# A change to a kernel

A Trainium2 kernel in raw Bass. Each change is traced through the code before it is run; then its result is given, and at the end why.

## The inputs

From the reference program:

~~~python
D_MODEL = 1024
BATCH = 1
SEQ = 512
DEPTH = 1
N_META = 16
HEAD_DIM = 64
FOX_HEADS = 8
FOX_WIDTH = FOX_HEADS * HEAD_DIM
RWKV_HEADS = 8
RWKV_WIDTH = RWKV_HEADS * HEAD_DIM
DECAY_LORA = 64
AAA_LORA = 64
GATE_LORA = 160
ATTN_BLOCK = 128
PEER_HEADS = 8
PEER_QDIM = 256
N_KEYS = 128
N_EXPERTS = N_KEYS * N_KEYS
PEER_TOPK = 16
PEER_CHUNK = 128
NORM_EPS = 1e-6
RWKV_GN_EPS = 64e-5
MASK_VALUE = -1e30
FOX_COLS = 3 * FOX_WIDTH + FOX_HEADS
RWKV_COLS = 3 * RWKV_WIDTH + DECAY_LORA + AAA_LORA + GATE_LORA
GATE_COLS = 2 * D_MODEL
IN_COLS = FOX_COLS + RWKV_COLS + GATE_COLS
kernel_name = 'fox_rwkv7_peer_hybrid_block'
_drawn_inputs = setup_inputs
def setup_inputs(seed: int = 0) -> dict:
    key = jax.random.key(seed)
    ks = iter(jax.random.split(key, 32))
    L = DEPTH
    def nrm(shape, scale):
        return scale * jax.random.normal(next(ks), shape, jnp.float32)
    def uni(shape, lo, hi):
        return jax.random.uniform(next(ks), shape, jnp.float32, lo, hi)
    return {
        'x': nrm((BATCH, SEQ, D_MODEL), 1.0),
        'meta_tokens': nrm((N_META, D_MODEL), 1.0),
        'norm1_g': 1.0 + nrm((L, D_MODEL), 0.02),
        'w_in': nrm((L, D_MODEL, IN_COLS), D_MODEL ** -0.5),
        'fox_q_norm': 1.0 + nrm((L, FOX_HEADS, HEAD_DIM), 0.02),
        'fox_k_norm': 1.0 + nrm((L, FOX_HEADS, HEAD_DIM), 0.02),
        'fox_f_bias': 4.0 + nrm((L, FOX_HEADS), 0.5),
        'rwkv_mu': uni((L, RWKV_COLS), 0.0, 1.0),
        'rwkv_w0': uni((L, RWKV_WIDTH), -6.0, -1.0),
        'rwkv_w_up': nrm((L, DECAY_LORA, RWKV_WIDTH), 0.1),
        'rwkv_a0': nrm((L, RWKV_WIDTH), 0.1),
        'rwkv_a_up': nrm((L, AAA_LORA, RWKV_WIDTH), 0.5 * AAA_LORA ** -0.5),
        'rwkv_g_up': nrm((L, GATE_LORA, RWKV_WIDTH), GATE_LORA ** -0.5),
        'rwkv_k_k': 0.85 + nrm((L, RWKV_WIDTH), 0.05),
        'rwkv_k_a': 1.0 + nrm((L, RWKV_WIDTH), 0.05),
        'rwkv_r_k': nrm((L, RWKV_HEADS, HEAD_DIM), 0.1),
        'rwkv_ln_g': 1.0 + nrm((L, RWKV_WIDTH), 0.02),
        'rwkv_ln_b': nrm((L, RWKV_WIDTH), 0.02),
        'w_branch_fox': nrm((L, FOX_WIDTH, D_MODEL), FOX_WIDTH ** -0.5),
        'w_branch_rwkv': nrm((L, RWKV_WIDTH, D_MODEL), RWKV_WIDTH ** -0.5),
        'w_out': nrm((L, D_MODEL, D_MODEL), D_MODEL ** -0.5),
        'norm2_g': 1.0 + nrm((L, D_MODEL), 0.02),
        'peer_w_q': nrm((L, D_MODEL, PEER_HEADS * PEER_QDIM), D_MODEL ** -0.5),
        'peer_sub_k1': nrm((L, N_KEYS, PEER_QDIM // 2), (PEER_QDIM // 2) ** -0.5),
        'peer_sub_k2': nrm((L, N_KEYS, PEER_QDIM // 2), (PEER_QDIM // 2) ** -0.5),
        'peer_u': nrm((L, N_EXPERTS, D_MODEL), D_MODEL ** -0.5),
        'peer_v': nrm((L, N_EXPERTS, D_MODEL), 0.5),
    }
def setup_inputs(seed=0):
    import zlib
    import numpy as np
    out = dict(_drawn_inputs(seed))
    spreads = {}
    factors = {'fox_q_norm': 5.257, 'fox_k_norm': 5.183, 'rwkv_ln_g': 2.832, 'rwkv_ln_b': 2.907}
    for name, (base, spread) in spreads.items():
        noise = np.random.default_rng([zlib.crc32(name.encode()), seed]).standard_normal(out[name].shape)
        drawn = base * np.exp(spread * noise) if base else spread * noise
        out[name] = __import__('jax').numpy.asarray(drawn.astype(out[name].dtype))
    for name, factor in factors.items():
        out[name] = (out[name] * factor).astype(out[name].dtype)
    return out
~~~

## The kernel

This version passes the check below. Parts that the changes do not touch are left out, as marked.

~~~python
from contextlib import ExitStack
import numpy as np
import concourse.bass as bass
from concourse import mybir
F32 = mybir.dt.float32
F32R = mybir.dt.float32r
BF16 = mybir.dt.bfloat16
U32 = mybir.dt.uint32
ALU = mybir.AluOpType
ACT = mybir.ActivationFunctionType
AX = mybir.AxisListType
P = 128
# ... lines 13 to 16 left out
T = N_META + SEQ
TH = T // 2
HD = 64
NH = 8
W5 = NH * HD
NP4 = W5 // P
NQ = SEQ // P
CONSTS = ("ident", "blockones", "blockmean", "ones")
# ... lines 25 to 44 left out
TOPK = 16
# ... lines 46 to 60 left out
def norm_and_project(nc, d, keep):
    cols, zT = keep["cols"], keep["zT"]
    with ExitStack() as ctx:
        def sb(name, shape, dt=F32):
            return ctx.enter_context(nc.sbuf_tensor(name, shape, dt))
        def sem(name):
            s = ctx.enter_context(nc.semaphore(name))
            keep["spent"].append(s.num)
            return s
# ... lines 70 to 80 left out
        loaded = sem("loaded")
# ... lines 82 to 106 left out
        def _(sp):
            sp.dma_start(cols[:], d["cols"]).then_inc(loaded, 16)
            sp.dma_start(keep["ones"][:], d["ones"]).then_inc(loaded, 16)
# ... lines 110 to 117 left out
            for name in CONSTS:
                if name != "ones":
                    sp.dma_start(keep[name][:], d[name]).then_inc(loaded, 16)
            sp.wait_ge(loaded, 16 * (1 + len(CONSTS)))
        @block.scalar
        def _(act):
# ... lines 124 to 129 left out
            act.wait_ge(loaded, 32)
# ... lines 131 to 163 left out
                split(n, n)
            dve.wait_ge(rooted, 2)
            def x_low(k):
                dve.wait_ge(x_hi, k + 1)
                nc.vector.tensor_tensor(xl[:, k], sq[:, k], xh[:, k].bitcast(F32), ALU.subtract).then_inc(x_lo, 1)
            for k in range(KD):
                nc.vector.scalar_tensor_tensor(out=sq[:, k], in0=hT[:, k], scalar=cols[:, C_G1 + k:C_G1 + k + 1],
                                               in1=rstd[:], op0=ALU.mult, op1=ALU.mult).then_inc(scaled, 1)
                if k >= 1:
                    x_low(k - 1)
            x_low(KD - 1)
            def evac(n, s):
                dve.wait_ge(z_done, n + 1)
                nc.vector.tensor_copy(zT[:, n, TH:T], ps[:, 2 * s + 1, 0:TH]).then_inc(evac_b, 1)
            evac(0, 0)
            split(2, 2)
            evac(1, 1)
            with dve.Fori(3, 39, 3) as n0:
                for s in range(3):
                    split(n0 + s, s)
                    evac(n0 + (s - 1), (s - 1) % 3)
            for n in range(39, NZ):
                split(n, n % 3)
                evac(n - 1, (n - 1) % 3)
            evac(NZ - 1, (NZ - 1) % 3)
        @block.tensor
        def _(pe):
            pe.wait_ge(loaded, 32)
            for k in range(KD):
                pe.wait_ge(squared, k + 1)
                for half in range(2):
                    mm = nc.tensor.matmul(ps_ms[:, half, 0:TH], keep["ones"][:], sq[:, k, half * TH:(half + 1) * TH],
                                          start=(k == 0), stop=(k == KD - 1))
            mm.then_inc(summed, 1)
            def tile(n, s):
                pe.wait_ge(w_lo, n + 1)
                if isn(n, 3):
                    pe.wait_ge(evac_a, n - 2)
                    pe.wait_ge(evac_b, n - 2)
                for k in range(KD):
                    if isinstance(n, int) and n == 0:
                        pe.wait_ge(x_lo, k + 1)
                    for half in range(2):
                        t = slice(half * TH, (half + 1) * TH)
                        mm = matmul3(nc, ps[:, 2 * s + half, 0:TH], (wh[:, s, k], wl[:, s, k]),
                                     (xh[:, k, t], xl[:, k, t]), k == 0, k == KD - 1)
                mm.then_inc(z_done, 1)
            loop(pe, tile)
class Chain:
    def __init__(self, eng, sem, base=0):
        self.eng, self.sem, self.base, self.n = eng, sem, base, 0
    def __call__(self, instruction):
        self.n += 1
        instruction.then_inc(self.sem, 1)
        self.eng.wait_ge(self.sem, self.base + self.n)
def fox_attention(nc, d, keep):
    zT, cols, yfT = keep["zT"], keep["cols"], keep["yfT"]
    UNITS = [(u // NQ, u % NQ) for u in range(2 * NQ)]
    NU = len(UNITS)
    KQ = HD + 2
    NT = 2 * NP4
    TILES = [(n // 2, n % 2) for n in range(NT)]
    keys = [N_META + P * (i + 1) for i in range(NQ)]
    def pieces(a, b):
        return [(a, b)] if b <= 512 or a >= 512 else [(a, 512), (512, b)]
    def wait(eng, sem, value):
        if not isinstance(value, int) or value > 0:
            eng.wait_ge(sem, value)
    def pairs(eng, pair):
        pair(0)
        with eng.Fori(1, NP4 - 1) as it:
            pair(it)
        pair(NP4 - 1)
    def shifts(it):
        return range(NP4) if not isinstance(it, int) or it < NP4 - 1 else range(NSHIFT % NP4)
    with ExitStack() as ctx:
        def sb(name, shape, dt=F32):
            return ctx.enter_context(nc.sbuf_tensor(name, shape, dt))
        def sem(name):
            s = ctx.enter_context(nc.semaphore(name))
# ... lines 244 to 249 stand in the diff
        rqk = sb("rqk", [P, NP4, T])
        qk = sb("qk", [P, NH, 2, T])
        qcur = sb("qcur", [P, 2, T])
        vtok = sb("vtok", [P, NP4, 5, P])
        vcur = sb("vcur", [P, 5, P])
        pr = sb("pr", [P, 2, T])
        ptS = sb("ptS", [P, 2, 5, P])
        nmx = sb("nmx", [P, 2])
        rsum = sb("rsum", [P, 2])
        rinv = sb("rinv", [P, 2])
        diff = sb("diff", [P, NP4, T])
        def rstd(n):
            return (rqk, diff)[n // NP4][:, n % NP4]
        s_ps = ctx.enter_context(nc.psum_tensor("s_ps", [P, 2, 1024], F32))
        pt_ps = ctx.enter_context(nc.psum_tensor("pt_ps", [P, 1024], F32))
# ... lines 265 to 274 stand in the diff
            sp.dma_start(mask[:], d["mask"]).then_inc(loaded, 16)
            sp.wait_ge(rows_made, 2)
            for h in range(NH):
                sp.dma_start(qk[HD:HD + 1, h, 0], cum[h:h + 1]).then_inc(gate_rows, 16)
                sp.dma_start(qk[HD + 1:HD + 2, h, 1], ncum[h:h + 1]).then_inc(gate_rows, 16)
# ... lines 280 to 285 stand in the diff
            def pair(it):
                wait(pool, scores, it * NU)
                nc.gpsimd.tensor_copy(qcur[0:KQ], qk[0:KQ, bass.ds(it * 2, 2), 0]).then_inc(q_copied, 1)
                wait(pool, pv_done, it * NU)
                nc.gpsimd.tensor_copy(vcur[:, 0:4], vtok[:, it, 0:4]).then_inc(v_copied, 1)
                nc.gpsimd.tensor_copy(vcur[0:16, 4], vtok[0:16, it, 4]).then_inc(v_copied, 1)
                wait(pool, shifted, it * NP4)
                for i in shifts(it):
                    z = zT[:, it * NP4 + (ZR + i)]
                    nc.gpsimd.tensor_tensor(diff[:, i, 0:1], keep["eps"][:, 3:4], z[:, 0:1],
                                            ALU.subtract).then_inc(diffed, 1)
                    nc.gpsimd.tensor_tensor(diff[:, i, 1:T], z[:, 0:T - 1], z[:, 1:T], ALU.subtract).then_inc(diffed, 1)
            pairs(pool, pair)
        @block.scalar
        def _(act):
            act.wait_ge(steps, 1)
            link = Chain(act, act_steps)
            link(nc.scalar.activation(fg[:, 1], fg[:, 0], ACT.Abs))
            link(nc.scalar.activation(fg[:, 1], fg[:, 1], ACT.Exp, scale=-1.0))
            link(nc.scalar.activation(fg[:, 2], fg[:, 1], ACT.Ln, bias=1.0))
            def square(n):
                m, j = TILES[n]
                if n >= 2:
                    act.wait_ge(summed, n - 1)
                nc.scalar.activation(sqk[:, n % 2], zT[:, (ZQ, ZK)[j] + m], ACT.Square).then_inc(squares, 1)
            square(0)
            for n, (m, j) in enumerate(TILES):
                if n + 1 < NT:
                    square(n + 1)
                act.wait_ge(summed, n + 1)
                nc.scalar.activation(rstd(n), s_ps[:, n % 2].rearrange("p (a b) -> p a b", a=2)[:, :, 0:TH], ACT.Ln,
                                     bias=keep["eps"][:, 1 - j:2 - j], scale=(1.0, 1.0 / HD)[j]).then_inc(roots, 1)
            for n in range(NT):
                act.wait_ge(roots, NT + n)
                nc.scalar.activation(rstd(n), rstd(n), ACT.Exp, scale=-0.5).then_inc(roots, 1)
            for m in range(NP4):
                act.wait_ge(v_turned, m + 1)
                nc.scalar.copy(vtok[:, m, 0:4], pt_ps[:, 0:512]).then_inc(v_ready, 1)
                nc.scalar.copy(vtok[0:16, m, 4], pt_ps[0:16, 512:640]).then_inc(v_ready, 1)
            def pair(it):
                def exp(u):
                    n, b = keys[UNITS[u][1]], u % 2
                    act.wait_ge(maxed, it * NU + u + 1)
                    wait(act, turned, it * NU + (u - 1))
                    wait(act, normed, it * NU + (u - 1))
                    nc.scalar.activation(pr[:, b, 0:n], s_ps[:, b, 0:n], ACT.Exp, bias=nmx[:, b:b + 1],
                                         scale=1.0, accum_out=rsum[:, b:b + 1]).then_inc(expd, 1)
                def pt_out(u):
                    i, b = UNITS[u][1], u % 2
                    act.wait_ge(turned, it * NU + u + 1)
                    wait(act, pv_done, it * NU + (u - 1))
                    nc.scalar.copy(ptS[:, b, 0:i + 1], pt_ps[:, 0:P * (i + 1)]).then_inc(pt_ready, 1)
                    nc.scalar.copy(ptS[0:16, b, i + 1], pt_ps[0:16, 512:640]).then_inc(pt_ready, 1)
                exp(0)
                for u in range(NU):
                    if u + 1 < NU:
                        exp(u + 1)
                    pt_out(u)
            pairs(act, pair)
        @block.vector
        def _(dve):
            link = Chain(dve, steps)
            link(nc.vector.tensor_scalar(fg[:, 0], zT[0:NH, ZFG], cols[0:NH, C_FB:C_FB + 1], None, ALU.add))
            link(nc.vector.tensor_scalar(fg[:, 3], fg[:, 0], 0.0, None, ALU.min))
            dve.wait_ge(act_steps, 3)
            link(nc.vector.tensor_tensor(fg[:, 3], fg[:, 3], fg[:, 2], ALU.subtract))
            link(nc.vector.memset(fg[:, 2], 0.0))
            link(nc.vector.tensor_tensor_scan(cum, fg[:, 3], fg[:, 2], 0.0, ALU.add, ALU.add))
            nc.vector.tensor_scalar(ncum, cum, -1.0, None, ALU.mult).then_inc(rows_made, 1)
            for n, (m, j) in enumerate(TILES):
                dve.wait_ge(roots, NT + n + 1)
                for e in range(2):
                    r, c0 = slice(e * HD, e * HD + HD), (C_QN, C_KN)[j] + m
                    nc.vector.scalar_tensor_tensor(out=qk[0:HD, 2 * m + e, j], in0=zT[r, (ZQ, ZK)[j] + m],
                                                   scalar=cols[r, c0:c0 + 1], in1=rstd(n)[r], op0=ALU.mult,
                                                   op1=ALU.mult).then_inc(qk_ready, 1)
            prepared = link.n
            def values_out(it):
                dve.wait_ge(pv_done, it * NU + NU)
                nc.vector.tensor_copy(yfT[:, it], pv_ps[:]).then_inc(y_out, 1)
            def pair(it):
                link = Chain(dve, steps, it * NU + prepared)
                def row_max(u):
                    n, b = keys[UNITS[u][1]], u % 2
                    dve.wait_ge(scores, it * NU + u + 1)
                    nc.vector.reduce_max(nmx[:, b:b + 1], s_ps[:, b, 0:n], AX.X, negate=True).then_inc(maxed, 1)
                def norm(u):
                    n, b = keys[UNITS[u][1]], u % 2
                    dve.wait_ge(expd, it * NU + u + 1)
                    link(nc.vector.reciprocal(rinv[:, b:b + 1], rsum[:, b:b + 1]))
                    nc.vector.tensor_scalar(pr[:, b, 0:n], pr[:, b, 0:n], rinv[:, b:b + 1], None,
                                            ALU.mult).then_inc(normed, 1)
                def shift(i):
                    dve.wait_ge(diffed, it * 2 * NP4 + 2 * i + 2)
                    nc.vector.scalar_tensor_tensor(out=zT[:, it * NP4 + (ZR + i)], in0=diff[:, i],
                                                   scalar=cols[:, bass.ds(it * NP4 + (C_MU + i), 1)],
                                                   in1=zT[:, it * NP4 + (ZR + i)], op0=ALU.mult,
                                                   op1=ALU.add).then_inc(shifted, 1)
                row_max(0)
                for u in range(NU):
                    if u + 1 < NU:
                        row_max(u + 1)
                    norm(u)
                    if u % 2 and u // 2 in shifts(it):
                        shift(u // 2)
                    if u == 0 and not (isinstance(it, int) and it == 0):
                        values_out(it - 1)
            pairs(dve, pair)
            values_out(NP4 - 1)
        @block.tensor
        def _(pe):
            for n in range(NT):
                pe.wait_ge(squares, n + 1)
                if n >= 2:
                    pe.wait_ge(roots, n - 1)
                for half in range(2):
                    mm = nc.tensor.matmul(s_ps[:, n % 2, half * 512:half * 512 + TH], keep["blockones"][:],
                                          sqk[:, n % 2, half * TH:half * TH + TH], start=True, stop=True)
                mm.then_inc(summed, 1)
            for m in range(NP4):
                if m >= 1:
                    pe.wait_ge(v_ready, 2 * m)
                for j in range(4):
                    nc.tensor.transpose(pt_ps[:, j * P:j * P + P], zT[:, ZV + m, j * P:j * P + P], keep["ident"][:])
                nc.tensor.transpose(pt_ps[0:16, 512:640], zT[:, ZV + m, 512:T], keep["ident"][:]).then_inc(v_turned, 1)
            def score(it, u):
                (e, i), b = UNITS[u], u % 2
                n, q0 = keys[i], N_META + P * i
                if u == 0:
                    pe.wait_ge(q_copied, it + 1)
                wait(pe, expd, it * NU + (u - 1))
                for x, y in pieces(0, n):
                    x0 = max(x, n - P)
                    kt = qk[0:KQ, it * 2 + e, 1]
# ... lines 420 to 426 stand in the diff
                def turn(u):
                    i, b = UNITS[u][1], u % 2
                    pe.wait_ge(normed, it * NU + u + 1)
                    wait(pe, pt_ready, it * 2 * NU + 2 * u)
                    for j in range(i + 1):
                        nc.tensor.transpose(pt_ps[:, j * P:j * P + P], pr[:, b, j * P:j * P + P], keep["ident"][:])
                    nc.tensor.transpose(pt_ps[0:16, 512:640], pr[:, b, (i + 1) * P:(i + 1) * P + 16],
                                        keep["ident"][:]).then_inc(turned, 1)
                def values(u):
                    (e, i), b = UNITS[u], u % 2
                    out = pv_ps[e * HD:e * HD + HD, i * P:i * P + P]
                    if u == 0:
                        pe.wait_ge(v_copied, it * 2 + 2)
                        wait(pe, y_out, it)
                    pe.wait_ge(pt_ready, it * 2 * NU + 2 * u + 2)
                    for j in range(i + 2):
                        k = P if j <= i else 16
                        mm = nc.tensor.matmul(out, vcur[0:k, j, e * HD:e * HD + HD], ptS[0:k, b, j],
                                              start=(j == 0), stop=(j == i + 1))
                    mm.then_inc(pv_done, 1)
                for u in range(NU):
                    turn(u)
                    if u + 2 < NU:
                        score(it, u + 2)
# ... lines 451 to 457 stand in the diff
            pe.wait_ge(v_ready, 2 * NP4)
            pairs(pe, pair)
def rwkv_inputs(nc, d, keep):
    zT, cols = keep["zT"], keep["cols"]
    L, Lx, kk, ka, bonus, g = (keep[n] for n in ("L", "Lx", "kk", "ka", "bonus", "g"))
    with ExitStack() as ctx:
        def sb(name, shape, dt=F32):
            return ctx.enter_context(nc.sbuf_tensor(name, shape, dt))
        def sem(name):
            return ctx.enter_context(nc.semaphore(name))
        tanh_w = sb("tanh_w", [HD, T])
        wa_up = sb("wa_up", [P, W5])
        g_up = sb("g_up", [P, 2, W5])
        reset = sb("reset", [P, T])
        a = sb("a_rate", [P, 2, T])
        sq = sb("r_sq", [P, 2, T])
        rk = sb("r_rk", [P, 2, T])
        rn = sb("r_rn", [P, NP4, T])
        lora_ps = ctx.enter_context(nc.psum_tensor("lora_ps", [P, 3, 2, 512], F32))
        sum_ps = ctx.enter_context(nc.psum_tensor("sum_ps", [P, 2, 512], F32))
        def squares_bank(m):
            return (sum_ps[:], lora_ps[:, 2])[m % 2][:, :, 0:TH]
        loaded = sem("r_loaded")
        squashed = sem("r_squashed")
        lora_done = sem("r_lora_done")
        lora_out = sem("r_lora_out")
        kk_raw = sem("r_kk_raw")
        squared = sem("r_squared")
        summed = sem("r_summed")
        bounded = sem("r_bounded")
        inverted = sem("r_inverted")
        rk_ready = sem("r_rk_ready")
        rk_summed = sem("r_rk_summed")
        bonus_out = sem("r_bonus_out")
        steps = sem("r_steps")
        block = ctx.enter_context(nc.Block())
        @block.sync
        def _(sp):
            sp.dma_start(wa_up[:], d["wa_up"]).then_inc(loaded, 16)
            sp.dma_start(g_up[:], d["g_up"]).then_inc(loaded, 16)
            sp.dma_start(reset[:], d["reset"]).then_inc(loaded, 16)
        @block.vector
        def _(dve):
            def col(c, m):
                return cols[:, c + m:c + m + 1]
            for m in range(NP4):
                nc.vector.tensor_scalar(kk[:, m], zT[:, ZRK + m], col(C_KK, m), None, ALU.mult).then_inc(kk_raw, 1)
            for m in range(NP4):
                dve.wait_ge(summed, m + 1)
                nc.vector.tensor_scalar(rn[:, m], squares_bank(m), 1e-24, None, ALU.max).then_inc(bounded, 1)
            link = Chain(dve, steps)
            dve.wait_ge(kk_raw, NP4)
            dve.wait_ge(inverted, NP4 + 1)
            link(nc.vector.tensor_tensor(kk[:], kk[:], rn[:], ALU.mult))
            def bonus_of(m):
                dve.wait_ge(rk_summed, m + 1)
                nc.vector.tensor_tensor(bonus[:, m], sum_ps[:, :, 0:TH], zT[:, ZRV + m], ALU.mult).then_inc(bonus_out, 1)
            dve.wait_ge(loaded, 48)
            for m in range(NP4):
                r, k, am = zT[:, ZR + m], zT[:, ZRK + m], a[:, m % 2]
                dve.wait_ge(lora_out, 3 * m + 3)
                link(nc.vector.tensor_scalar(Lx[:, m], L[:, m], -float(np.exp(-0.5)), None, ALU.mult))
                link(nc.vector.tensor_tensor_scan(L[:, m], reset[:], Lx[:, m], 0.0, ALU.mult, ALU.add))
                link(nc.vector.tensor_tensor(Lx[:, m], L[:, m], Lx[:, m], ALU.subtract))
                link(nc.vector.tensor_scalar(ka[:, m], am, 1.0, col(C_KA, m), ALU.subtract, ALU.mult))
                link(nc.vector.scalar_tensor_tensor(out=k, in0=ka[:, m], scalar=1.0, in1=k, op0=ALU.add, op1=ALU.mult))
                link(nc.vector.tensor_tensor(ka[:, m], kk[:, m], am, ALU.mult))
                nc.vector.scalar_tensor_tensor(out=rk[:, m % 2], in0=r, scalar=col(C_RK, m), in1=k, op0=ALU.mult,
                                               op1=ALU.mult).then_inc(rk_ready, 1)
                if m >= 1:
                    bonus_of(m - 1)
            bonus_of(NP4 - 1)
        @block.scalar
        def _(act):
            nc.scalar.activation(tanh_w[:], zT[0:HD, ZWA], ACT.Tanh).then_inc(squashed, 1)
            nc.scalar.activation(zT[:, ZGD], zT[:, ZGD], ACT.Sigmoid).then_inc(squashed, 1)
            nc.scalar.activation(zT[32:64, ZFG], zT[32:64, ZFG], ACT.Sigmoid).then_inc(squashed, 1)
            def square(m):
                act.wait_ge(kk_raw, m + 1)
                if m >= 2:
# ... lines 538 to 556 left out
        def _(pe):
# ... lines 558 to 567 left out
            pe.wait_ge(loaded, 48)
            pe.wait_ge(squashed, 3)
            pe.wait_ge(bounded, NP4)
            def lora(m):
# ... lines 572 to 574 left out
                for half in range(2):
                    t = slice(half * TH, half * TH + TH)
                    nc.tensor.matmul(lora_ps[:, 0, half, 0:TH], wa_up[0:HD, c], tanh_w[:, t], start=True, stop=True)
                    nc.tensor.matmul(lora_ps[:, 1, half, 0:TH], wa_up[HD:P, c], zT[HD:P, ZWA, t], start=True, stop=True)
# ... lines 579 to 590 left out
def rwkv_recurrence(nc, d, keep):
    zT, L, Lx, kk, ka, yT = (keep[n] for n in ("zT", "L", "Lx", "kk", "ka", "yT"))
    NLEV = len(LEVELS)
    R = HD + C
    HP = NP4 // 2
    with ExitStack() as ctx:
        def sb(name, shape, dt=F32):
            return ctx.enter_context(nc.sbuf_tensor(name, shape, dt))
        def sem(name):
            return ctx.enter_context(nc.semaphore(name))
# ... lines 601 to 612 left out
        toks = sb("toks", [P, 2, 3, NP4, HD])
        rhs = sb("rhs", [P, NP4, HD])
        nu = sb("nu", [P, NP4, HD])
        last = sb("last", [P, NP4, NCH])
        ST = sb("ST", [P, NP4, HD])
        ps = ctx.enter_context(nc.psum_tensor("r_ps", [P, 8, 512], F32))
        loaded = sem("k_loaded")
# ... lines 620 to 625 left out
        turned = sem("k_turned")
# ... lines 627 to 638 left out
        y_out = sem("k_y_out")
# ... lines 640 to 666 left out
        def _(sp):
            sp.dma_start(mgram[:], d["mgram"]).then_inc(loaded, 16)
            sp.dma_start(mlev[:], d["mlev"]).then_inc(loaded, 16)
            sp.dma_start(eye8[:], d["eye8"]).then_inc(loaded, 16)
            sp.wait_ge(loaded, 48)
            sp.dma_start(keep["wb_fox"][:], d["w_branch"][:, 0]).then_inc(loaded, 16)
            sp.wait_ge(loaded, 64)
        @block.scalar
        def _(act):
            def scale(c, b):
                t = bass.ds(c * C, C)
                if isn(c, 2):
                    act.wait_ge(scaled, 4 * c - 4)
                    act.wait_ge(turned, 3 * c - 3)
# ... lines 681 to 684 left out
            def prepare(c, b):
                for j, bank in enumerate((6, 7, 0)):
                    act.wait_ge(turned, 3 * c + j + 1)
                    x = ps[0:C, bank].rearrange("c (p e f) -> c p e f", p=NP4, e=2)
                    for e in range(2):
                        nc.scalar.copy(toks[e * HD:e * HD + C, b, j], x[:, :, e]).then_inc(tok_out, 1)
# ... lines 691 to 704 left out
        def _(dve):
            nc.vector.memset(ps[32:64], 0.0).then_inc(started, 1)
            nc.vector.memset(ST[:], 0.0).then_inc(started, 1)
            dve.wait_ge(loaded, 48)
# ... lines 709 to 731 left out
            def level(c, b, lv):
# ... lines 733 to 740 left out
                for g in range(2):
                    dve.wait_ge(grown, n * 2 + g + 1)
                    x0 = kinds(lv)[0]
                    i = inv[0:R, b, x0:2, g * HP:g * HP + HP]
                    nc.vector.tensor_tensor(i, i, ps[0:R, 4 + g, x0 * HP * C:2 * HP * C].rearrange(
                        "p (x a b) -> p x a b", x=2 - x0, a=HP), ALU.add).then_inc(grown_out, 1)
            def recur(c, b, lv):
                if lv == 3:
# ... lines 749 to 753 left out
                    nc.vector.tensor_tensor(ST[:], ST[:], last[:, :, bass.ds(c, 1)].broadcast_to([P, NP4, HD]),
                                            ALU.mult).then_inc(s_out, 1)
                    nc.vector.tensor_copy(yT[:, :, bass.ds(c * C, C)],
                                          ps[:, 7, 0:NP4 * C].rearrange("p (a b) -> p a b", a=NP4)).then_inc(y_out, 1)
# ... lines 758 to 760 left out
        def _(pe):
            pe.wait_ge(loaded, 48)
# ... lines 763 to 765 left out
            def heads(pairs=range(NP4)):
                return [(p, slice(e * HD, e * HD + HD), slice(e * HD, e * HD + C)) for p in pairs for e in range(2)]
            def prepare(c, b):
# ... lines 769 to 786 left out
                if isn(c, 2):
                    pe.wait_ge(rhs_out, c - 1)
                    pe.wait_ge(y_out, c - 1)
                    pe.wait_ge(s_add, c - 1)
                for j, (x, bank) in enumerate(((kt, 6), (bt, 7), (vt, 0))):
# ... lines 792 to 795 left out
                    for p in range(NP4):
                        mm = nc.tensor.transpose(ps[0:C, bank, p * P:p * P + P], x[:, b, p], keep["ident"][:])
                    mm.then_inc(turned, 1)
# ... lines 799 to 819 left out
            def sums(bank, col, width, terms, rows):
                for p in range(NP4):
                    for i in range(len(terms(0, slice(0, HD), slice(0, C)))):
# ... lines 823 to 827 left out
            def recur(c, b, lv):
                if lv == 0:
# ... lines 830 to 834 left out
                    sums(6, 0, HD, lambda p, f, t: [(ar[f, b, p, 0], ST[f, p]), (mk[t, b, p, 0:C], toks[t, b, 2, p])],
                         C).then_inc(rhs_done, 1)
                if lv == 1:
                    pe.wait_ge(rhs_out, c + 1)
                    alone()
                    sums(1, 0, HD, lambda p, f, t: [(inv[t, b, 1, p], rhs[t, p])], C).then_inc(u_done, 1)
                if lv == 2:
                    pe.wait_ge(u_out, c + 1)
                    if isn(c, 1):
                        pe.wait_ge(y_out, c)
                    alone()
                    sums(7, 256, HD, lambda p, f, t: [(toks[t, b, 0, p], toks[t, b, 2, p]), (toks[t, b, 1, p], nu[t, p])],
                         HD).then_inc(s_done, 1)
                    sums(7, 0, C, lambda p, f, t: [(ST[f, p], ar[f, b, p, 1]), (toks[t, b, 2, p], mk[t, b, p, C:2 * C]),
                                                   (nu[t, p], mb[t, b, p, C:2 * C])], HD).then_inc(y_done, 1)
            order(lambda c, b: None, prepare, level, recur, pe)
def rwkv_output(nc, d, keep):
# ... lines 852 to 854 left out
    with ExitStack() as ctx:
        def sb(name, shape, dt=F32):
            return ctx.enter_context(nc.sbuf_tensor(name, shape, dt))
        def sem(name):
            return ctx.enter_context(nc.semaphore(name))
# ... lines 860 to 864 left out
        mean, centred, squared, var, rooted, steps, loaded, gates, branch, gated_done = (sem("o_" + n) for n in (
            "mean", "centred", "squared", "var", "rooted", "steps", "loaded", "gates", "branch", "gated"))
        block = ctx.enter_context(nc.Block())
        @block.sync
        def _(sp):
            sp.dma_start(keep["wb_rwkv"][:], d["w_branch"][:, 1]).then_inc(loaded, 16)
            sp.wait_ge(loaded, 16)
# ... lines 872 to 932 left out
        def sb(name, shape, dt=F32):
            return ctx.enter_context(nc.sbuf_tensor(name, shape, dt))
        def sem(name):
            return ctx.enter_context(nc.semaphore(name))
# ... lines 937 to 994 left out
def second_norm(nc, d, keep):
    cols, acc, x2h, x2l, x2t = (keep[n] for n in ("cols", "acc", "x2h", "x2l", "x2t"))
    with ExitStack() as ctx:
        def sb(name, shape, dt=F32):
            return ctx.enter_context(nc.sbuf_tensor(name, shape, dt))
        def sem(name):
            return ctx.enter_context(nc.semaphore(name))
# ... lines 1002 to 1008 left out
        inverted, scaled, turned, gained, x_hi, x_lo, stored, g2_in, x2t_done = (sem("n_" + n) for n in (
            "inverted", "scaled", "turned", "gained", "x_hi", "x_lo", "stored", "g2_in", "x2t_done"))
# ... lines 1011 to 1026 left out
        def _(act):
            for k in range(KD):
                act.wait_ge(turned, k + 1)
# ... lines 1030 to 1044 left out
        def _(pe):
            pe.wait_ge(scaled, NQ)
            for k in range(KD):
                if k >= NBANK:
                    pe.wait_ge(gained, k - NBANK + 1)
                for i in range(NQ):
                    mm = nc.tensor.transpose(ps[:, k % NBANK, i * P:i * P + P], xn[:, i, k * P:k * P + P], keep["ident"][:])
                mm.then_inc(turned, 1)
# ... lines 1053 to 1105 left out
def peer_retrieval(nc, d, keep):
# ... lines 1107 to 1109 left out
    with ExitStack() as ctx:
        def sb(name, shape, dt=F32):
            return ctx.enter_context(nc.sbuf_tensor("q_" + name, shape, dt))
        def sem(name):
            return ctx.enter_context(nc.semaphore("q_" + name))
# ... lines 1115 to 1135 left out
        shifted = sb("shifted", [P, NQ, TOPK])
# ... lines 1137 to 1142 left out
        s_ps = ctx.enter_context(nc.psum_tensor("qs_ps", [P, 2, 512], F32))
# ... lines 1144 to 1147 left out
        loaded = sem("loaded")
        w_hi, w_lo, q_done, q_out, s_done, s_out, found, shift_done, exp_done, listed, turned, t_out, steps = (
            sem(n) for n in ("w_hi", "w_lo", "q_done", "q_out", "s_done", "s_out", "found", "shift_done",
                             "exp_done", "listed", "turned", "t_out", "steps"))
# ... lines 1152 to 1155 left out
        def _(sp):
            sp.dma_start(subk[:], d["subk"]).then_inc(loaded, 16)
            sp.dma_start(iota[:], d["iota16"]).then_inc(loaded, 16)
            sp.dma_start(keep["iota128"][:], d["iota128"]).then_inc(loaded, 16)
# ... lines 1160 to 1170 left out
        def _(act):
# ... lines 1172 to 1181 left out
            def copy_s(h):
                for b in range(2):
# ... lines 1184 to 1186 left out
                    nc.scalar.copy(s[:, b], s_ps[:, b]).then_inc(s_out, 1)
# ... lines 1188 to 1194 left out
            for h in range(PH):
                for j in range(UPH):
# ... lines 1197 to 1204 left out
                    if j == UPH - 1:
                        act.wait_ge(shift_done, h + 1)
                        nc.scalar.activation(gates[:], shifted[:], ACT.Exp).then_inc(exp_done, 1)
# ... lines 1208 to 1214 left out
            act.wait_ge(turned, 3)
            for j, bank in enumerate((q_ps[:, 0], q_ps[:, 1], s_ps[:, 0])):
# ... lines 1217 to 1227 left out
        def _(dve):
# ... lines 1229 to 1247 left out
            for h in range(PH):
# ... lines 1249 to 1286 left out
                nc.vector.tensor_tensor(shifted[:], ctop[:], ctop[:, :, 0:1].broadcast_to([P, NQ, TOPK]),
# ... lines 1288 to 1324 left out
        def _(pe):
# ... lines 1326 to 1332 left out
            def score(h):
                for b in range(2):
# ... lines 1335 to 1337 left out
                    for i in range(NQ):
                        mm = nc.tensor.matmul(s_ps[:, b, i * NK:i * NK + NK], qT[:, b, i * P:i * P + P], subk[:, b],
                                              start=True, stop=True)
                    mm.then_inc(s_done, 1)
            pe.wait_ge(loaded, 48)
# ... lines 1343 to 1356 left out
            for j, bank in enumerate((q_ps[:, 0], q_ps[:, 1], s_ps[:, 0])):
                for i in range(ND):
                    mm = nc.tensor.transpose(bank[:, i * P:i * P + P],
                                             picks[:, j, i].rearrange("p h k -> p (h k)"), keep["ident"][:])
                mm.then_inc(turned, 1)
# ... lines 1362 to 1372 left out
        def sb(name, shape, dt=F32):
            return ctx.enter_context(nc.sbuf_tensor("g_" + name, shape, dt))
        def sem(name):
            return ctx.enter_context(nc.semaphore("g_" + name))
# ... lines 1377 to 1470 left out
        def sb(name, shape, dt=F32):
            return ctx.enter_context(nc.sbuf_tensor(name, shape, dt))
        def sem(name):
            return ctx.enter_context(nc.semaphore(name))
# ... lines 1475 to 1585 left out
def build(nc, d):
    with ExitStack() as ctx:
        def sb(name, shape, dt=F32):
            return ctx.enter_context(nc.sbuf_tensor(name, shape, dt))
        keep = {"spent": []}
# ... lines 1591 to 1595 left out
        EPS_COLS = [EPS, HD * EPS, GN_EPS, 0.0]
# ... lines 1597 to 1656 left out
def layout(x, meta_tokens, norm1_g, w_in, fox_q_norm, fox_k_norm, fox_f_bias,
# ... lines 1658 to 1679 left out
    d["ident"] = np.eye(P, dtype=np.float32)
    d["blockones"] = np.kron(np.eye(2), np.ones((HD, HD))).astype(np.float32)
    d["ones"] = np.ones((P, P), np.float32)
    d["mask"] = np.where(np.tril(np.ones((P, P), bool)), 0.0, MASKED).astype(np.float32)
# ... lines 1684 to 1686 left out
    d["blockmean"] = d["blockones"] / HD
# ... lines 1688 to 1690 left out
    def both_parities(m):
        o = np.zeros((P,) + m.shape[1:], np.float32)
        o[0:C], o[HD:HD + C] = m, m
# ... lines 1694 to 1721 left out
~~~

## The check

Each version is built for the chip and then run in the instruction-level simulator with its race detector on. The run must end, and the outputs must be finite and agree with the reference within bounds. A version can fail by a data race, a semaphore race, a deadlock, NaN or inf, wrong values, a read of memory that it has not written, or a refusal by the build. The simulator fills memory that was never written with NaN and refuses most reads of bytes that still belong to an earlier tile.

## Change 1, to the kernel above

~~~diff
--- before.py
+++ after.py
@@ -244,6 +244,8 @@
             keep["spent"].append(s.num)
             return s
         mask = sb("mask", [P, P])
+        mask_b = sb("mask_b", [P, P], BF16)
+        ident_b = sb("ident_b", [P, P], BF16)
         fg = sb("fg", [NH, 6, T])
         cum, ncum = fg[:, 4], fg[:, 5]
         sqk = sb("sqk", [P, 2, T])
@@ -265,10 +267,10 @@
         pv_ps = ctx.enter_context(nc.psum_tensor("pv_ps", [P, 512], F32))
         (loaded, steps, act_steps, rows_made, gate_rows, squares, summed,
          roots, qk_ready, v_turned, v_ready, q_copied, v_copied, scores, maxed, expd, normed, turned, pt_ready,
-         pv_done, y_out, diffed, shifted) = (sem("f_" + n) for n in (
+         pv_done, y_out, diffed, shifted, mask_made) = (sem("f_" + n) for n in (
              "loaded", "steps", "act_steps", "rows_made",
              "gate_rows", "squares", "summed", "roots", "qk_ready", "v_turned", "v_ready", "q_copied", "v_copied",
-             "scores", "maxed", "expd", "normed", "turned", "pt_ready", "pv_done", "y_out", "diffed", "shifted"))
+             "scores", "maxed", "expd", "normed", "turned", "pt_ready", "pv_done", "y_out", "diffed", "shifted", "mask_made"))
         block = ctx.enter_context(nc.Block())
         @block.sync
         def _(sp):
@@ -280,6 +282,12 @@
         @block.gpsimd
         def _(pool):
             nc.gpsimd.memset(qk[HD:KQ], 1.0).then_inc(rows_made, 1)
+            pool.wait_ge(rows_made, 1)
+            nc.gpsimd.tensor_copy(ident_b[:], keep["ident"][:]).then_inc(mask_made, 1)
+            pool.wait_ge(loaded, 16)
+            pool.wait_ge(mask_made, 1)
+            nc.gpsimd.tensor_copy(mask_b[:], mask[:]).then_inc(mask_made, 1)
+            pool.wait_ge(mask_made, 2)
             pool.wait_ge(gate_rows, 32 * NH)
             pool.wait_ge(qk_ready, 2 * NT)
             pool.wait_ge(v_ready, 2 * NP4)
@@ -420,7 +428,7 @@
                     if x < x0:
                         nc.tensor.matmul(s_ps[:, b, x:x0], qcur[0:KQ, e, q0:q0 + P], kt[:, x:x0], start=True, stop=True)
                     nc.tensor.matmul(s_ps[:, b, x0:y], qcur[0:KQ, e, q0:q0 + P], kt[:, x0:y], start=True, stop=False)
-                    mm = nc.tensor.matmul(s_ps[:, b, x0:y], keep["ident"][:], mask[:, x0 - (n - P):y - (n - P)],
+                    mm = nc.tensor.matmul(s_ps[:, b, x0:y], ident_b[:], mask_b[:, x0 - (n - P):y - (n - P)],
                                           start=False, stop=True)
                 mm.then_inc(scores, 1)
             def pair(it):
@@ -451,7 +459,7 @@
                     elif not (isinstance(it, int) and it == NP4 - 1):
                         score(it + 1, u + 2 - NU)
                     values(u)
-            pe.wait_ge(loaded, 16)
+            pe.wait_ge(mask_made, 2)
             pe.wait_ge(roots, NT)
             score(0, 0)
             score(0, 1)
~~~

### Trace

1. The diff in order.
 - Hunk 1 adds `mask_b` and `ident_b`, each [128,128] BF16 in SBUF, 256 bytes per partition apiece.
 - Hunk 2 adds semaphore `mask_made`, last in the tuple and last in the name list.
 - Hunk 3 puts on the gpsimd queue, after the memset of `qk[HD:KQ]`: a wait on `rows_made` at 1, a copy to `ident_b`, waits on `loaded` at 16 and `mask_made` at 1, a copy to `mask_b`, and a wait on `mask_made` at 2.
 - Hunk 4 makes the mask matmul read `ident_b` and `mask_b`; it writes `s_ps[:, b, x0:y]` with start=False.
 - Hunk 5 changes the tensor queue's wait from `loaded` 16 to `mask_made` 2.

2. Space and names. Growth is 512 bytes per partition. The total cannot be formed, since the `keep` allocations are left out, so no sum is made. The tuple gains one name and the list gains one string, both at the end after `shifted`, so unpacking pairs them correctly. The fox `sem` helper records the number in `keep["spent"]`, as it does for its siblings.

3. Who writes what the new copies read? `keep["ident"]` is loaded in `norm_and_project` by `sp.dma_start(keep[name][:], d[name]).then_inc(loaded, 16)`, and sync ends that sequence with `sp.wait_ge(loaded, 16 * (1 + len(CONSTS)))`. CONSTS has four names, so the wait is 80: cols, ones and three others make five DMAs, or 80. All have landed before that block is left. `mask` is filled by `sp.dma_start(mask[:], d["mask"]).then_inc(loaded, 16)` in the fox block. The pool waits 16, the full count of the one DMA shown on that semaphore. Both sources are written before the read.

4. Are the copies legal on gpsimd? Source and destination are SBUF, with a FP32 to BF16 cast in a `tensor_copy`. The engine may not touch PSUM, and neither copy does. Both have 128 partitions and 128 elements.

5. The `mask_made` counts. Increment 1 comes from the `ident_b` copy. `pool.wait_ge(mask_made, 1)` precedes the second copy, so increment 2 comes only after the first has completed. Both increments come from one engine and are serialized by a wait. The tensor queue waits for 2 before `score(0, 0)`, which covers both operands. `mask_b` and `ident_b` are never rewritten, so later trips, the Fori body with it = 1 and 2 and the last pair with it = 3, need no further wait. This handoff is ordered.

6. The `rows_made` counts. Its increments in the printed code are:
 - pool: `nc.gpsimd.memset(qk[HD:KQ], 1.0).then_inc(rows_made, 1)`
 - vector: `nc.vector.tensor_scalar(ncum, cum, -1.0, None, ALU.mult).then_inc(rows_made, 1)`
 Before the change the only wait shown is `sp.wait_ge(rows_made, 2)`. Two is the sum of both, so it is met only when both have happened, in either order. The new line is `pool.wait_ge(rows_made, 1)`. Can the vector increment alone meet it? The question is whether anything orders the two.

7. Following the vector side: `ncum` comes after the `fg[:, 0]` step, `fg[:, 3]`, `dve.wait_ge(act_steps, 3)`, the subtract, the memset of `fg[:, 2]` and the scan. The scalar side waits on `steps` 1 and its own chain. Neither waits on anything the pool produces. Nothing orders the memset's completion before the vector increment, or the vector increment after the pool's wait. From value 0, either increment takes the semaphore to 1 and releases the pool. In time the memset is likely to finish first, since vector has several full-row operations and three activations ahead, but that is duration, not order.

8. Does this harm data? The instruction behind the wait copies `ident` to `ident_b` and does not touch `qk[64:66]`. If the wait is released by the vector increment while the memset is still writing, no byte read or written is shared. The later `pool.wait_ge(gate_rows, 32 * NH)` covers `qk`: 16 DMAs of 16 make 256, issued behind `rows_made` 2. So the values are safe either way. The fault is in the semaphore alone: a wait at 1 with two unordered increments from different engines. The check counts this class separately, so harmless data does not remove it.

9. Could program order on the pool settle it? The wait follows the memset's issue, but issue is not completion; the Trainium skill's GPSIMD Engine Reference says consecutive Pool instructions are not a barrier between its cores, and completion gates only what waits on the semaphore. The memset's increment may still be outstanding while vector's arrives. The ambiguity stays open.

10. The mask matmul. For n = 144, `pieces(0, 144)` gives (0,144): x0 = 16, and the mask slice is 0:128. For n = 528 the pieces are (0,512) and (512,528). In the first, x0 = 400 and the mask is 0:112; in the second, x0 = 512 and the mask is 112:128. Each stays in one bank and in range. Both operands are BF16, the output is FP32 PSUM, and each matmul carries its own operand pair. The preceding start=True matmul over exactly x0:y has set the written bits, so start=False adds. For n = 528 the unmasked 0:400 group is already complete before the next start in its bank.

11. Values. Identity and the zeros are exact in BF16. `MASKED` is defined out of view, but BF16 has FP32's exponent range, so a large negative rounds by under one percent and its exponential remains zero. No infinity follows from a value like -1e30. The scores keep their FP32 product.

12. Deadlock. Pool needs `loaded`, which sync issues before any wait, and its own increments. Tensor needs `mask_made` 2, met before the pool waits for `gate_rows`, `qk_ready` or `v_ready`. Those depend on tensor's norm and transpose work, issued before the new wait. No cycle exists. Dropping tensor's own `loaded` wait loses nothing, since it no longer reads `mask`.

13. Weighing: operands, bounds, numbers and the new handoff hold. The one fault is `pool.wait_ge(rows_made, 1)`, reachable by the pool memset's or vector `ncum`'s increment with no order between them. It is met early in the fox block. The forecast is a semaphore race; what remains uncertain is whether the detector reports a wait the memset would satisfy first in simulated time.

Verdict before the run: it fails with a semaphore race (chance of passing: 27 in 100).

### Result

The version failed with a semaphore race.

~~~text
SemaphoreRace: Pool (I-950) waits for semaphore $120 f_rows_made >= 1, which can be met by Pool (I-948) (incremented it to 1) and also by DVE (I-1375) (incremented it to 2): on hardware the wait may pass after either.
~~~

## Trying a fix

Steps 6 to 9 found this: Pool I-950 is `pool.wait_ge(rows_made, 1)`, I-948 the memset's increment, and DVE I-1375 the unordered `ncum` increment. The `ident_b` copy needs neither, so the wait is deleted; `sp.wait_ge(rows_made, 2)` still counts both.

~~~diff
--- before.py
+++ after.py
@@ -283,5 +283,4 @@
         def _(pool):
             nc.gpsimd.memset(qk[HD:KQ], 1.0).then_inc(rows_made, 1)
-            pool.wait_ge(rows_made, 1)
             nc.gpsimd.tensor_copy(ident_b[:], keep["ident"][:]).then_inc(mask_made, 1)
             pool.wait_ge(loaded, 16)
~~~

Only the wait for 2 remains on `rows_made`, and it needs both increments. The memset and the two copies share no bytes, and `qk` is still ordered for its later readers through `rows_made` 2 and `gate_rows`. The `mask_made` counts are unchanged and come from one queue. A small risk remains that the mixed FP32 and BF16 accumulation or the rounded mask was hidden by this stop. Chance of passing: 91 in 100.

The patched version failed with a data race.

~~~text
RaceCondition: Serialization hazard (Pool instruction with Q7 core 0 writing SBUF partitions 64-79 then Pool instruction with Q7 core 4 writing SBUF partitions 64-79): the earlier instruction is Pool instruction #9 and engine Pool is only synchronized with Pool instructions through #8 when the current instruction issues; two Q7 cores both reading, or both writing, the same 16 SBUF partitions at the same time can corrupt data and hang the Pool engine (seen on trn2 hardware). Make the Pool engine wait for the earlier instruction's completion before it issues the current one.
Earlier instruction:
I-948 :  PL Memset out=[dt.float32@qk_set+540672:[[8448, 2], [1, 8448]]] mode=Const constant=1065353216  update:S[f_rows_made]++1
Current instruction:
I-949 :  PL TensorCopy out=[dt.bfloat16@ident_b_set:[[128, 128], [1, 128]]] in=[dt.float32@ident_set:[[128, 128], [1, 128]]]  update:S[f_mask_made]++1
~~~

### A second try, on top of the first

The first try removed the ambiguous wait, and the semaphore race is gone, but its claim that the copy needed no wait was wrong. Disjoint bytes do not suffice on Pool. I-948 is the memset of `qk[HD:KQ]`, starting at partition 64, so core 0 writes partitions 64-79. I-949 is the `ident_b` copy over all 128 partitions, in which core 4 writes 64-79. With no wait between them both cores may write there at once: Pool instruction #9 is the memset, and Pool is synchronized only through #8. The copy added in front of any wait brings this about. The repair must prove the memset complete without letting the vector increment stand in for it. `rows_made` gets exactly two increments, the memset's and `ncum`'s, so a wait for 2 supplies that.

~~~diff
--- before.py
+++ after.py
@@ -283,4 +283,5 @@
         def _(pool):
             nc.gpsimd.memset(qk[HD:KQ], 1.0).then_inc(rows_made, 1)
+            pool.wait_ge(rows_made, 2)
             nc.gpsimd.tensor_copy(ident_b[:], keep["ident"][:]).then_inc(mask_made, 1)
             pool.wait_ge(loaded, 16)
~~~

A value of 2 is reached only after both increments, so the memset is complete before the copy, and no other pair of increments can meet the wait. Vector reaches `ncum` with only scalar's `act_steps`, and scalar needs only `steps`, so no cycle runs through Pool. The two copies stay separated by `mask_made` 1, and later Pool work by `mask_made` 2. What is left is an unseen fault in the BF16 mask matmul or its values. Chance of passing: 92 in 100.

The patched version passed the check.

The pass confirms the wait for 2, the BF16 mask path and the values in the simulator; the patched version was not run on a chip. It cures both faults but adds more order than needed: Pool's copies now wait for vector's `ncum` too, giving up their overlap with that chain. The first try's "needs neither" is false: the copy needs the memset complete. A semaphore that only the memset increments would order the `ident_b` copy behind the memset without the wait for vector; that was not run.

## Why change 1 failed

The first message shows the rule: a wait for at least a count races with an increment that it does not count when that increment can stand in for one that it counts and is ordered neither after the wait nor after the increments that the wait counts. Here vector's increment was ordered after neither the wait for 1 nor the memset's increment. Before the change the only printed wait on `rows_made` was for 2, the sum of both producers, so order between them did not matter.

The second run adds a rule: a Pool instruction must wait for an earlier one when different Q7 cores would both read, or both write, the same 16 partitions, even at different bytes. The cores are counted from the operand's start partition, so the memset from partition 64 and a copy from partition 0 use different cores there. Before the change no such copy followed the memset. The next Pool work stood behind `gate_rows`, whose DMAs sync issues only after both increments of `rows_made`.

By the code, the early wait was not harmless on a chip (not run). If vector's increment met it while the memset was still writing, the two cores could overlap, which the message says can corrupt data and hang the Pool engine. A full count of 2 shuts out both faults.

The trace in hindsight. The forecast was right. Steps 6 and 7 decided it: two unordered producers, a new wait for 1, and a vector chain that waits on nothing from Pool. Step 8 is false where it says that the values are safe either way and that the fault is in the semaphore alone: the second run shows that the memset and the `ident_b` copy must not overlap, although they share no byte. Step 9 had the fact in hand, that issue is not completion, but used it only for the count. One clause of step 12 is false: `gate_rows` depends on sync's DMAs behind `rows_made` 2, that is on the Pool memset and vector's `ncum`, not on tensor's work; only `qk_ready` and `v_ready` depend on that. Its conclusion, no cycle, stands. The recounts hold: 80 for the five constant and column loads, 256 for `gate_rows`, and mask slices 0:112 and 112:128 at n = 528. Step 13's doubt is settled: the memset did come first in simulated time, and the detector still reported it. Step 2's space total and step 11's `MASKED` rested on left-out lines; the patched version keeps both BF16 tiles and the same values, so the simulator accepts them there.

To carry over. When a change adds a wait for a partial count on a semaphore that several engines increment, list every producer and check that no unordered one can supply that count, even when the full-sum wait was sound. Before calling the wait needless, check on Pool which Q7 cores the two instructions put on the same partitions: disjoint bytes are not enough.
